# A change to a kernel

A Trainium2 kernel in raw Bass. Each change is traced through the code before it is run; then its result is given, and at the end why.

## The inputs

From the reference program:

~~~python
D_MODEL = 1024
BATCH = 1
SEQ = 256
DEPTH = 1
CTX_LEN = 256
GRID_W = 64
D_MIX = D_MODEL
RW_WIDTH = D_MIX // 2
RW_HEAD = 64
RW_HEADS = RW_WIDTH // RW_HEAD
DECAY_LORA = 64
AAA_LORA = 64
MLA_WIDTH = D_MIX - RW_WIDTH
MLA_HEADS = 8
QK_NOPE = 64
QK_ROPE = 32
QK_DIM = QK_NOPE + QK_ROPE
V_HEAD = MLA_WIDTH // MLA_HEADS
Q_LORA = 384
KV_LORA = 256
AXIS_DIM = QK_ROPE // 2
ROPE_THETA = 10000.0
Q_BLOCK = 128
NORM_EPS = 1e-6
LNX_EPS = 64e-5
ATTN_SCALE = QK_DIM ** -0.5
N_SHIFT = 3 * RW_WIDTH + 2 * DECAY_LORA + 2 * AAA_LORA
MLA_LAT = Q_LORA + KV_LORA + QK_ROPE
D_IN = N_SHIFT + RW_WIDTH + MLA_LAT + MLA_WIDTH
SPLITS = (N_SHIFT, N_SHIFT + RW_WIDTH, N_SHIFT + RW_WIDTH + MLA_LAT)
DEPTH_2 = 2
CHUNK = 64
N_META = 16
N_HEADS = 8
N_KV_HEADS = 2
HEAD_DIM = 128
KV_GROUP = N_HEADS // N_KV_HEADS
ATTN_WIDTH = N_HEADS * HEAD_DIM
IDX_HEADS = 8
IDX_DIM = 64
TOPK_MAX = 256
Q_BLOCK_2 = 64
RNN_WIDTH = D_MODEL
RNN_BLOCKS = 8
RNN_BLOCK_DIM = RNN_WIDTH // RNN_BLOCKS
def setup_inputs(seed=0):
    out = dict(first_inputs(seed))
    for name, value in second_inputs(seed + 1).items():
        if name != "x":
            out[name + "_2"] = value
    return out
def setup_inputs(seed=0):
    import zlib
    import numpy as np
    out = dict(_drawn_inputs(seed))
    spreads = {}
    factors = {'rw_w2': 7.85,
     'rw_a0': 3.393,
     'rw_kk': 3.256,
     'rw_ka': 3.158,
     'rw_lnx_g': 2.97,
     'rw_lnx_b': 4.525,
     'mla_q_norm_g': 8.0,
     'mla_kv_norm_g': 5.397,
     'mix_norm_g_2': 2.793,
     'q_norm_g_2': 8.0,
     'k_norm_g_2': 8.0,
     'rnn_ba_2': 8.0,
     'rnn_bx_2': 8.0,
     'conv_dw_b_2': 4.258,
     'conv_ln_g_2': 6.856,
     'conv_ln_b_2': 6.216,
     'ffn_norm_g_2': 4.344}
    for name, (base, spread) in spreads.items():
        noise = np.random.default_rng([zlib.crc32(name.encode()), seed]).standard_normal(out[name].shape)
        drawn = base * np.exp(spread * noise) if base else spread * noise
        out[name] = jnp.asarray(drawn.astype(out[name].dtype))
    for name, factor in factors.items():
        out[name] = (out[name] * factor).astype(out[name].dtype)
    return out
~~~

## The kernel

This version passes the check below. Parts that the changes do not touch are left out, as marked.

~~~python
from contextlib import ExitStack
import numpy as np
import concourse.bass as bass
from concourse import mybir
F32 = mybir.dt.float32
ALU = mybir.AluOpType
ACT = mybir.ActivationFunctionType
AX_X = mybir.AxisListType.X
P = 128
D = 1024
KD = D // P
TX = 256
# ... lines 13 to 22 left out
IDX_SCALE = 512 ** -0.5
TOPK = 64
BIG = 1e30
TAKEN = -3e38
LAYERS = 2
FT = 22
QUADS = FT - 2
DOWNS = 12
RING = 4
SLOT = 2048
ARENA = 39168
ADA, WIN, UQ, UKV, WO1, R1 = 0, 8, 26, 28, 29, 33
GATE_N = (10, 12, 14, 16)
ADA_ORDER = (0, 4, 1, 5, 2, 6, 3, 7)
STREAM = [*ADA_ORDER, 18, 14, 8, 15, 9, 12, 10, 13, 11, 16, 17, *range(19, 26), *range(27, 34)]
LORA, N1 = 26, 34
SHIFTS = (8, 9, 11, 13, 15, 17, 18)
PLAIN_N = 19
SHIFT_PARTS = ("abgched", *("agchebd",) * 6)
SHIFT_ORDER = (12, 13, 4, 5, 6, 7, 0, 1, 2, 3, 8, 9, 10, 11)
(QI_S, KW_S, GA_S, FF_S, DN_S, N2) = (0, 2, 17, 54, 76, 87)
NS = N2 + 1
(Q_J, K_J, XR_J, V_J, YG_J, GTR_J, GTA_J, OR_J, GTC_J, OA_J, OC_J, WO_J, MIXES) = (
    0, 4, 7, 11, 18, 22, 26, 30, 34, 38, 42, 46, 50)
# ... lines 47 to 53 stand in the diff
              for late in ({27: 4, 28: 8, 29: 3, 30: 7, 31: 5, 32: 3, 33: 4, 34: 4, 35: 1},
                           {27: 5, 28: 5, 29: 6, 30: 8, 31: 6, 32: 4, 33: 3, 34: 2})]
LSTREAM = [*range(3), *range(3, 7), 7, 13, 14, *range(9, 13), 8, 15, 16, 21, *range(17, 21), *range(22, 26),
           *range(30, 34), *range(26, 30), *range(38, 42), *range(34, 38), *range(42, 76)]
QT = [(0, META), (META, P), (META + P, P)]
KT = [(0, P), (P, P), (2 * P, T2 - 2 * P)]
KEYS = [META, META + P, T2]
def key_tiles(t):
    return [(at, min(n, KEYS[t] - at)) for at, n in KT if at < KEYS[t]]
CONST0 = [("ident", 128), ("ones", 128)]
CONST1 = [("blk", 128), ("perm32", 32), ("mcos", TX), ("msin", TX), ("mask", 256),
          ("lev", 384), ("restart", T1)]
CONST2 = [("perm128", 128), ("perm64", 128), ("cosa", T2), ("sina", T2), ("cosi", T2), ("sini", T2),
          ("adm", 3 * T2)]
PARAM1 = [("norm_g", 8), ("ada_b", 24), ("c", 16), ("mu", 28), ("w0", 8), ("a0", 8), ("kk", 4), ("ka", 4),
          ("rk", 4), ("lnx_g", 4), ("lnx_b", 4), ("q_g", 3), ("kv_g", 2), ("final_g", 8)]
PARAM2 = [("mix_g", 8), ("q_g", 1), ("k_g", 1), ("conv_w", 32), ("conv_b", 8), ("ba", 8), ("bx", 8),
          ("lam", 8), ("dw_w", 248), ("dw_b", 8), ("ln_g", 8), ("ln_b", 8), ("ffn_g", 8)]
BRANCH = {**{OR_J + f: 0 for f in range(4)}, **{OA_J + f: 1 for f in range(4)}, **{OC_J + f: 2 for f in range(4)}}
def total(spec):
    return sum(n for _, n in spec)
def place(spec, name):
    at = 0
    for known, n in spec:
# ... lines 78 to 85 left out
def build(nc, x_h, const0_h, const1_h, const2_h, param1_h, param2_h, meta_h, w1_h, w2_h, out_h):
    with ExitStack() as ctx:
# ... lines 88 to 91 left out
        PS = ctx.enter_context(nc.psum_tensor("PS", [P, 8, 512], F32))
# ... lines 93 to 99 left out
        arena = sb("arena", [P, ARENA])
# ... lines 101 to 200 left out
        TQ = cut(37752, 4, T2)
# ... lines 202 to 211 left out
        WT, VR = TQ[64:72, 3, :], SB[:, 0:2, :]
# ... lines 213 to 216 left out
        HALF = T2 // 2
# ... lines 218 to 221 left out
        CSUM = TQ[:, 1:3, :]
        TPROJ, TATT, TCNV, TMIX = (cut(at, 4, 4, HALF) for at in (20344, 7024, 24696, 0))
# ... lines 224 to 256 left out
        SCAN_COUNTS = dict(
# ... lines 258 to 261 left out
        SCAN = [dict(zip(SCAN_COUNTS, zeroed[d * len(SCAN_COUNTS):])) for d in range(2)]
# ... lines 263 to 271 left out
        def halves(h):
            return slice(64 * h, 64 * h + 64)
# ... lines 274 to 338 left out
        consts2_in, params2_in, fm_ready, fn_added, mix_in, h_made = (
            sem("consts2_in"), sem("params2_in"), sem("fm_ready"), sem("fn_added"), sem("mix_in"), sem("h_made"))
        out_in = sem("out_in")
        def counted(rows):
            return {key: i + 1 for i, key in enumerate(key for row in rows for key in row)}
        def last_parts(j, *names):
            return [(name, j) for name in names if j in MIXED]
        def f0_at(j):
            return 2 * MIXED.index(j) + 1
        def f1_at(j):
            return 2 * MIXED.index(j) + 2
        PRODUCTS = counted([[("a", j), *last_parts(j - 1, "e"), ("g", j), ("c", j), *last_parts(j - 1, "d"), ("b", j)]
                            if j in MIXED else [*last_parts(j - 1, "e"), ("f0", j), *last_parts(j - 1, "d"), ("f1", j)]
                            for j in range(MIXES)] + [last_parts(MIXES - 1, "e", "d")])
        COPIES = counted([[("a", j), *last_parts(j - 1, "e"), ("g", j), ("c", j), *last_parts(j - 1, "d")]
                          if j in MIXED else
                          [*last_parts(j - 1, "e", "d")] if j in BRANCH or j >= WO_J else
                          [*last_parts(j - 1, "e"), ("f0", j), *last_parts(j - 1, "d"), ("f1", j)]
                          for j in range(MIXES)] + [last_parts(MIXES - 1, "e", "d")])
        LAYER_COUNTS = dict(
            made=5, kept=5, gained=2 * KD, gate_scaled=2, sq=2 * KD, added=2, sums=2, root=2, normed=2 * KD, wi_made=1, wi_kept=1, v_turned=3, v_kept=3, iroped=2, logits=4,
            relu=4, relu_used=4, qk_sq=2, qk_sums=3, qk_read=3, qk_root=1, qk_normed=1, swapped=3, swap_used=3, scores=6, max=6, exp=6,
            prob=6, pt_made=6, pt_kept=6, o_made=6, o_kept=6, gate_made=2,
            gate_kept=2, up_made=2, up_kept=2, down_used=8, fold_made=12, h_added=KD, quad_part=3 * QUADS,
# ... lines 363 to 377 stand in the diff
        for shared, names in IN_ORDER.items():
            before = 0
            for name, n in names.items():
                L[name] = L[shared]
                for base in BASE:
                    base[name] = base[shared] + before
                before += n
        def slot_of(l, n):
            return R1 + l * NS + n
        def lslot(l, n, *shape):
            return shaped(ring[:, slot_of(l, n) % RING, :], *shape)
        def lslot_wait(pe, l, n):
            pe.wait_ge(slot_in[slot_of(l, n) % RING], 16 * (slot_of(l, n) // RING + 1))
            if n >= DN_S:
                pe.wait_ge(down_in[slot_of(l, n) % RING], 16 * (l * DOWNS // RING + (n - DN_S) // RING + 1))
        def first_token(l):
            return META if l == LAYERS - 1 else 0
        def rounds(l):
            return [(t, g) for t in range(3) for g in range(2) if t or l < LAYERS - 1]
        def slot_free(sp, n):
            if n < WIN:
                sp.wait_ge(tile_made, n + 1)
            elif n in GATE_N:
                sp.wait_ge(tile_made, WIN + GATE_N.index(n) + 1)
# ... lines 402 to 409 left out
            else:
# ... lines 411 to 418 left out
                elif i < FF_S:
                    j = mix_of(i)
                    sp.wait_ge(L["products"], B["products"] + PRODUCTS["d" if j in MIXED else "f1", j])
# ... lines 422 to 431 left out
        def mix_halves(l, j):
            return token_halves(l) if j >= WO_J or j in BRANCH else (slice(0, HALF), slice(HALF, T2))
        def mix_source(j):
            if j in BRANCH:
                return ((YG, None), (AT, TATT), (CVG, TCNV))[BRANCH[j]]
# ... lines 437 to 444 left out
        def plain_to(j, f):
# ... lines 446 to 449 left out
            elif j in CV_J:
                i, odd = divmod(CV_J.index(j), 2)
                f0, f1 = (CVG[:, 2 * i, :], CVG[:, 2 * i + 1, :]) if odd else (CVA[:, 2 * i, 30:], CVA[:, 2 * i + 1, 30:])
# ... lines 453 to 462 left out
        def copies(j):
            i = MIXED.index(j) % 2
            return CAU[i], CGE[j >= 12][:, i]
        def f0_free(engine, l, j):
            B = BASE[l]
            if j in MIXED:
# ... lines 469 to 475 left out
        def f1_free(engine, l, j):
            B = BASE[l]
            if j in MIXED:
# ... lines 479 to 485 left out
        def projected(engine, l, j):
            B = BASE[l]
            if j in MIXED:
                engine.wait_ge(L["mixes"], B["mixes"] + f1_at(j))
            engine.wait_ge(L["copies"], B["copies"] + COPIES["d" if j in MIXED else "f1", j])
        def plain_tokens(l, j):
            early = K_J <= j < YG_J
            return slice(0 if early else first_token(l), T2)
        def token_halves(l):
            q0 = first_token(l)
            mid = (q0 + T2) // 2
            return slice(q0, mid), slice(mid, T2)
# ... lines 498 to 517 left out
        def sync_layers(sp):
            for n in range(R1, R1 + LAYERS * NS):
# ... lines 520 to 523 left out
                else:
                    fp, ks = down_slot(i - DN_S)
                    to = ring[:, n % RING, 0:512 * len(ks)].rearrange("p (k e c) -> p k e c", e=2, c=256)
                    of = w2_h[l, DN_S + ks[0]:DN_S + ks[-1] + 1].rearrange("k p (e c) -> p k e c", e=2)
                    cols = slice(256 * fp, 256 * fp + 256)
                    sp.dma_start(to[:, :, 0, :], of[:, :, 0, cols]).then_inc(slot_in[n % RING], 16)
                    sp.dma_start(to[:, :, 1, :], of[:, :, 1, cols]).then_inc(down_in[n % RING], 16)
# ... lines 531 to 534 left out
        def tensor_layers(pe, l):
            mm = nc.tensor.matmul
            B, NW = BASE[l], slice(0, T2)
            NQ = slice(first_token(l), T2)
            def sum_parts(src, bank, nw, done):
                mm(PS[:, bank, nw], ones, src[:, nw], start=True, stop=True).then_inc(done, 1)
            def norm_sums(nth, bank, nw):
                pe.wait_ge(L["added"], B["added"] + nth + 1)
                sum_parts(SQN if nth else SQS, bank, nw, L["sums"])
# ... lines 544 to 546 left out
            for m in range(4):
# ... lines 548 to 555 left out
                if m == 0 and l == 0:
                    pe.wait_ge(fn_added, 1)
                    sum_parts(SQF, 4, slice(META, T2), fn_sums)
# ... lines 559 to 570 left out
            def operands(j):
                src, halves_of = mix_source(j)
                n0, n1 = mix_halves(l, j)
                x = src.rearrange("p (k e) t -> p k e t", e=2)
                n = n0.stop - n0.start
                return x[:, :, 0], x[:, :, 1], [halves_of[:, i, :, 0:n] for i in range(4)], n0, n1
            def banks(j):
                n = mix_halves(l, j)[0]
# ... lines 579 to 581 left out
            def summed(j, i):
                pe.wait_ge(L["summed"], B["summed"] + 4 * MIXED.index(j) + i)
            def product_a(j):
                even, _, _, n0, _ = operands(j)
                lslot_wait(pe, l, mix_slot(j))
                f0_free(pe, l, j - 2)
                product(banks(j)[0], quarters(l, mix_slot(j))[0], even[..., n0], start=True).then_inc(L["products"], 1)
            def product_g(j):
                summed(j, 1)
                f1_free(pe, l, j - 2)
                product(banks(j)[2], MS[MIXED.index(j) % 2][:, 0], operands(j)[2][0], start=True
# ... lines 593 to 603 left out
            def product_c(j):
                summed(j, 2)
                pe.wait_ge(L["copies"], B["copies"] + COPIES["a", j])
                product(banks(j)[0], MS[MIXED.index(j) % 2][:, 1], operands(j)[2][1]).then_inc(L["products"], 1)
            def product_h(j):
                _, odd, _, _, n1 = operands(j)
                summed(j, 3)
                pe.wait_ge(L["copies"], B["copies"] + COPIES["g", j])
                product(banks(j)[2], MS[MIXED.index(j) % 2][:, 2], odd[..., n1])
            def product_b(j):
                _, odd, _, n0, _ = operands(j)
                product(banks(j)[1], quarters(l, mix_slot(j))[1], odd[..., n0]).then_inc(L["products"], 1)
# ... lines 616 to 622 left out
            def logits(i):
                t, g = divmod(i, 2)
                nk = slice(0, KEYS[t + 1])
# ... lines 626 to 686 left out
                t, g = R[r]
                _, rows = QT[t]
                pe.wait_ge(L["pt_kept"], B["pt_kept"] + r + 1)
                tiles = key_tiles(t)
                for s, (_, n) in enumerate(tiles):
                    last = mm(PS[:, 4, 0:4 * rows], Vb[0:n, s, P * g:P * g + P], PT[0:n, s, :, 0:rows],
                              start=s == 0, stop=s == len(tiles) - 1)
                last.then_inc(L["o_made"], 1)
            def before(j):
                if j == 1:
                    pe.wait_ge(L["kept"], B["kept"] + 5)
                    for t in range(2):
                        last = nc.tensor.transpose(PS[:, 4, 8 * t:8 * t + 8], WT[:, META + P * t:META + P * t + P],
                                                   ident[64:72, 64:72])
                    last.then_inc(L["wi_made"], 1)
                if 2 <= j < 6:
                    logits(j - 2)
                if 8 <= j < 11:
                    head_sums(j - 8)
                if j in (GA_J, GA_J + 1):
                    gate_inputs(2 * (j - GA_J))
                if j in SCORES[:len(R)]:
                    scores(SCORES.index(j))
                if j == OR_J:
# ... lines 711 to 718 stand in the diff
                if j in (GA_J, GA_J + 1):
                    gate_inputs(2 * (j - GA_J) + 1)
                if j - 1 in SCORES[:len(R)]:
# ... lines 722 to 741 stand in the diff
                        pe.wait_ge(L["in_halves"], B["in_halves"] + 1)
# ... lines 743 to 759 stand in the diff
                    product_h(j)
                    product_b(j)
                elif j == WO_J:
                    pe.wait_ge(L["gated"], B["gated"] + 11)
                    plain(j, 0, range(6))
                    plain(j, 1, range(6))
                    pe.wait_ge(L["mix_halves"], B["mix_halves"] + 4)
                    plain(j, 0, range(6, 7))
                    plain(j, 1, range(6, 7))
                    pe.wait_ge(L["gated"], B["gated"] + 12)
                    plain(j, 0, range(7, 8))
                    plain(j, 1, range(7, 8))
                else:
                    plain(j, 0, range(4))
                    if j - 1 in MIXED:
                        product_e(j - 1)
                    plain(j, 0, range(4, 8))
                    if j - 1 in MIXED:
                        product_d(j - 1)
                    within(j)
                    plain(j, 1, range(8))
            product_e(MIXES - 1)
            product_d(MIXES - 1)
            f0_free(pe, l, MIXES - 2)
# ... lines 784 to 802 left out
            n0, n1 = token_halves(l)
            nh = n0.stop - n0.start
            def products(nth, w, sums, even, odd, ts):
                a11, a12, _, a22 = w
                a, c, b, g, e, h, d = regions(nth, nh)
                return ((a, a11, even, n0), (b, a12, odd, n0), (c, sums[1], ts[1], None), (g, sums[0], ts[0], None),
                        (e, sums[2], ts[2], None), (h, sums[3], odd, n1), (d, a22, ts[3], None))
            for j in range(QUADS):
# ... lines 811 to 820 left out
                made = products(j, quarters(l, n), [WS[j % 4][:, i] for i in range(4)], NT[:, 0::2, :], NT[:, 1::2, :],
                                [TN[:, i, :, 0:nh] for i in range(4)])
# ... lines 823 to 834 left out
            for s in range(DOWNS):
# ... lines 836 to 843 left out
                made = products(fp, quarters(l, DN_S + s), [WS[s % 4][:, i] for i in range(4)], FA[:, 0::2, :],
                                FA[:, 1::2, :], [TF[:, i, :, 0:nh] for i in range(4)])
# ... lines 846 to 860 left out
        def scalar_layers(act, l):
            a = nc.scalar.activation
            B, NW, q2l = BASE[l], slice(0, T2), q2[l]
            Q0 = first_token(l)
            NQ = slice(Q0, T2)
            def inverse_root(out, sums, n, done):
                a(out, sums, ACT.Ln, bias=EPSB, scale=1.0 / n)
                nc.scalar.drain()
                a(out, out, ACT.Exp, scale=-0.5).then_inc(done, 1)
# ... lines 870 to 878 left out
            if l == 0:
                act.wait_ge(fn_sums, 1)
                inverse_root(RSF[:, META:T2], PS[:, 4, META:T2], D, fn_root)
                act.wait_ge(mix_in, 1)
                inverse_root(RS2[:, 0, :], MIX, D, L["root"])
                act.wait_ge(h_made, 1)
            else:
                act.wait_ge(L["sums"], B["sums"] + 1)
                inverse_root(RS2[:, 0, :], PS[:, 5, NW], D, L["root"])
# ... lines 888 to 902 left out
            def width(j):
                n = mix_halves(l, j)[0]
                return n.stop - n.start
            def copy_a(j):
                act.wait_ge(L["products"], B["products"] + PRODUCTS["a", j])
                if MIXED.index(j) >= 2:
# ... lines 909 to 915 left out
            def copy_g(j):
                act.wait_ge(L["products"], B["products"] + PRODUCTS["g", j])
                if MIXED.index(j) >= 2:
# ... lines 919 to 940 left out
            def rectify(i):
                nk = slice(0, KEYS[i // 2 + 1])
# ... lines 943 to 952 left out
            def swap(b):
# ... lines 954 to 957 left out
                if b < 2:
                    last = swap_halves(TQ[:, :, NQ], Qb[:, 4 * b:4 * b + 4, NQ], 64)
                else:
                    last = swap_halves(TQ[:, 0:2, :], Kb, 64)
                last.then_inc(L["swapped"], 1)
            def open_gates(p):
                projected(act, l, CV_J[2 * p + 1])
                nc.scalar.drain()
                a(CVG[:, 2 * p:2 * p + 2, :], CVG[:, 2 * p:2 * p + 2, :], ACT.Sigmoid).then_inc(L["glu"], 1)
            def open_branch(to, j, done):
# ... lines 968 to 970 left out
                if done:
                    last.then_inc(L["gts"], 1)
# ... lines 973 to 997 left out
                a(AT[:, 4 * g:4 * g + 4, first:first + rows], PS[:, 4, 0:4 * rows].rearrange("p (j q) -> p j q", j=4),
                  ACT.Copy).then_inc(L["o_kept"], 1)
            def keep_gates(part):
                for i in range(4 * part, 4 * part + 4):
                    act.wait_ge(L["ga_made"], B["ga_made"] + i + 1)
                    to, bias = (RG, "ba") if i < 8 else (IG, "bx")
                    a(to[:, i % 8, :], PS[:, 4 + i % 4, NW], ACT.Sigmoid, bias=q2l[bias][:, i % 8:i % 8 + 1]
                      ).then_inc(L["ga_kept"], 1)
            def square(i):
                act.wait_ge(L["conv_cent"], B["conv_cent"] + 1)
                return a(CSQ[:, 4 * i:4 * i + 4, NQ], CVG[:, 4 * i:4 * i + 4, NQ], ACT.Square)
            def conv_silu(i):
                act.wait_ge(L["conv_normed"], B["conv_normed"] + 1)
                for k in range(4 * i, 4 * i + 4):
                    last = a(CVG[:, k, NQ], CVG[:, k, NQ], ACT.Silu, bias=q2l["ln_b"][:, k:k + 1],
                             scale=q2l["ln_g"][:, k:k + 1])
                return last
            def gain(j, tiles=(0, 1)):
                for k in (2 * (j - WO_J) + f for f in tiles):
                    act.wait_ge(L["mixed"], B["mixed"] + k + 1)
                    a(GH[:, k, NQ], H[:, k, NQ], ACT.Identity, scale=q2l["ffn_g"][:, k:k + 1]).then_inc(L["gained"], 1)
                    a(SQ2[:, k, NQ], H[:, k, NQ], ACT.Square).then_inc(L["sq"], 1)
            for j in range(MIXES):
                if j in (GA_J, GA_J + 1):
# ... lines 1022 to 1038 stand in the diff
                    if j >= WO_J + 2:
                        gain(j - 2, (1,))
# ... lines 1041 to 1046 stand in the diff
                        keep_d(j - 1)
                if j in (GA_J, GA_J + 1):
                    keep_gates(2 * (j - GA_J) + 1)
                if j == 0:
                    nc.scalar.drain()
                    swap_halves(KSW, KIb, 32).then_inc(L["iswap2"], 1)
                if j == 1:
                    act.wait_ge(L["wi_made"], B["wi_made"] + 1)
                    a(WI.rearrange("p t h -> p (t h)"), PS[:, 4, 0:16], ACT.Copy).then_inc(L["wi_kept"], 1)
                if 2 <= j < 6:
                    rectify(j - 2)
                if j == 5:
                    projected(act, l, Q_J + 3)
                    nc.scalar.drain()
                    for i in range(2):
                        last = a(SQ2[:, 4 * i:4 * i + 4, NQ], Qb[:, 4 * i:4 * i + 4, NQ], ACT.Square)
                    last.then_inc(L["qk_sq"], 1)
                if j == 6:
                    projected(act, l, K_J)
                    nc.scalar.drain()
                    a(KSQ, Kb, ACT.Square).then_inc(L["qk_sq"], 1)
                if j == 7:
                    open_gates(0)
                if 8 <= j < 11:
# ... lines 1071 to 1100 left out
                    for i in range(8):
                        last = a(RG[:, i, :], RG[:, i, :], ACT.Tanh, scale=CF[:, i:i + 1])
                    last.then_inc(L["decays"], 1)
                if j == 21:
                    act.wait_ge(L["i_used"], B["i_used"] + 1)
                    for i in range(2):
                        last = a(U4[:, 4 * i:4 * i + 4, :], DEC[:, 4 * i:4 * i + 4, :], ACT.Square)
                    last.then_inc(L["dec_sq"], 1)
                if j == 24:
                    act.wait_ge(L["sq_in"], B["sq_in"] + 1)
                    for i in range(2):
                        last = a(U4[:, 4 * i:4 * i + 4, :], U4[:, 4 * i:4 * i + 4, :], ACT.Sqrt)
                    last.then_inc(L["b_root"], 1)
                if j == 25:
                    projected(act, l, YG_J + 3)
                    for i in range(2):
                        last = a(YG[:, 4 * i:4 * i + 4, NQ], YG[:, 4 * i:4 * i + 4, NQ], ACT.Gelu_apprx_tanh)
                    last.then_inc(L["yg_gelu"], 1)
                if j == 28:
                    open_branch(GTS[0][:, 0:4, NQ], GTR_J + 2, False)
                    open_branch(GTS[0][:, 4:8, NQ], GTR_J + 4, True)
                if j == 31:
                    open_branch(GTS[1][:, 0:4, NQ], GTA_J + 2, False)
                if j == 34:
# ... lines 1125 to 1140 stand in the diff
            copy_e(MIXES - 1)
            keep_d(MIXES - 1)
            gain(MIXES - 1)
            act.wait_ge(L["sums"], B["sums"] + 2)
            inverse_root(RSN[:, NQ], PS[:, 4, NQ], D, L["root"])
            for i in range(2):
                act.wait_ge(L["gate_scaled"], B["gate_scaled"] + i + 1)
                a(SG[:, i, NQ], SG[:, i, NQ], ACT.Silu).then_inc(L["gate_kept"], 1)
            n0, n1 = token_halves(l)
            nh = n0.stop - n0.start
            for j in range(QUADS):
                act.wait_ge(L["quad_part"], B["quad_part"] + 3 * j + 1)
                a(CA[:, j % 2, 0:nh], regions(j, nh)[0], ACT.Copy).then_inc(L["quad_copied"], 1)
                if j % 2 == 0:
                    act.wait_ge(L["quad_read"], B["quad_read"] + j + 1)
                    a(SGH[:, :, 0:nh], GR[:, 1:5, 0:nh], ACT.Silu).then_inc(L["silu_kept"], 1)
            for fp in range(4):
                act.wait_ge(L["fold_made"], B["fold_made"] + 3 * fp + 1)
                a(CA[:, fp % 2, 0:nh], regions(fp, nh)[0], ACT.Copy).then_inc(L["fold_copied"], 1)
        def add_tiles(v, out, tiles, half):
            v.tensor_tensor(half, tiles[:, 0:4], tiles[:, 4:8], ALU.add)
            v.drain()
            v.tensor_tensor(half[:, 0:2], half[:, 0:2], half[:, 2:4], ALU.add)
            v.drain()
            return v.tensor_tensor(out, half[:, 0], half[:, 1], ALU.add)
        def weight_sums(e, w, to):
# ... lines 1167 to 1169 left out
            e.tensor_tensor(to[:, 2], a11, a21, ALU.subtract)
            e.drain()
            e.tensor_tensor(to[:, 1], to[:, 0], a11, ALU.subtract)
            e.drain()
            return e.tensor_tensor(to[:, 3], a12, to[:, 1], ALU.subtract)
        def token_sums(e, even, odd, to, n0, n1):
            nh = n0.stop - n0.start
            to = to[..., 0:nh]
            e.tensor_tensor(to[:, 0], even[..., n1], even[..., n0], ALU.subtract)
            e.tensor_tensor(to[:, 2], odd[..., n1], even[..., n1], ALU.subtract)
            e.drain()
            e.tensor_tensor(to[:, 1], odd[..., n1], to[:, 0], ALU.subtract)
            e.drain()
            return e.tensor_tensor(to[:, 3], odd[..., n0], to[:, 1], ALU.subtract)
        def vector_layers(dve, l):
# ... lines 1185 to 1187 left out
            B, NW, q2l = BASE[l], slice(0, T2), q2[l]
            Q0 = first_token(l)
            NQ = slice(Q0, T2)
# ... lines 1191 to 1198 left out
            def open_tiles(lo, hi):
                dve.wait_ge(L["glu"], B["glu"] + hi // 2)
# ... lines 1201 to 1268 left out
            front, back = slice(0, HALF), slice(HALF, T2)
            tt(TPROJ[:, 0], x[:, :, 0, back], x[:, :, 0, front], ALU.subtract)
            tt(TPROJ[:, 2], x[:, :, 1, back], x[:, :, 0, back], ALU.subtract).then_inc(L["in_halves"], 1)
# ... lines 1272 to 1284 left out
            def sum_f0(j):
                n0 = mix_halves(l, j)[0]
                n = n0.stop - n0.start
# ... lines 1288 to 1294 left out
            def sum_f1(j):
                n0 = mix_halves(l, j)[0]
                n = n0.stop - n0.start
# ... lines 1298 to 1300 left out
            def scores_of(i):
                t, g = divmod(i, 2)
                nk = slice(0, KEYS[t + 1])
# ... lines 1304 to 1311 left out
            def largest(t, lo, hi):
                nk = slice(0, KEYS[t + 1])
# ... lines 1314 to 1336 left out
            def rotate(b):
# ... lines 1338 to 1341 left out
                tt(TQ[:, 0:n, nw], TQ[:, 0:n, nw], over(sina[:, nw], n), ALU.mult)
                tt(to, to, over(cosa[:, nw], n), ALU.mult)
                dr()
                tt(to, to, TQ[:, 0:n, nw], ALU.add).then_inc(L["swap_used"], 1)
# ... lines 1346 to 1370 left out
            n0, n1 = token_halves(l)
            nh = n0.stop - n0.start
            tmp = TMP[:, :, 0:nh].rearrange("p (f n) t -> p f n t", f=2)
            def halved(x):
                return x[:, :, NQ].rearrange("p f (n t) -> p f n t", n=2)
            def gate(j):
                b, fp = BRANCH[j], (j - OR_J) % 4
                dve.wait_ge(L["gts"], B["gts"] + b + 1)
                gates, to = GTS[b % 2][:, 2 * fp:2 * fp + 2], MG[:, 2 * fp:2 * fp + 2]
                if j in MIXED:
                    dve.wait_ge(L["copies"], B["copies"] + COPIES["d", j])
                    gates, to, made, part = halved(gates), halved(to), tmp, tmp
                else:
                    dve.wait_ge(L["products"], B["products"] + PRODUCTS["f1", j])
                    gates, to, made = gates[:, :, NQ], to[:, :, NQ], PS[:, 2 * (j % 2):2 * (j % 2) + 2, NQ]
                    part = TMP.rearrange("p (f n) t -> p f (n t)", f=2)[:, :, 0:T2 - Q0]
                dr()
                if b == 0:
                    tt(to, made, gates, ALU.mult).then_inc(L["gated"], 1)
                else:
                    tt(part, made, gates, ALU.mult)
                    dr()
                    tt(to, to, part, ALU.add).then_inc(L["gated"], 1)
            def merge_sums(fp):
                dr()
                token_sums(v, MG[:, 2 * fp, :], MG[:, 2 * fp + 1, :], TMIX[:, :, fp], n0, n1
                           ).then_inc(L["mix_halves"], 1)
            done = 0
# ... lines 1399 to 1426 stand in the diff
                    gate(j - 1)
                if j == 2:
                    dve.wait_ge(L["wi_kept"], B["wi_kept"] + 1)
                    ts(WI, WI, IDX_SCALE, None, ALU.mult)
                    dr()
                if j == 3:
                    scores_of(0)
                if j == 4:
                    scores_of(1)
                if j == 5:
                    scores_of(2)
                    largest(0, 0, 2)
                if j == 6:
                    scores_of(3)
                    largest(0, 2, 4)
                if j == 7:
                    largest(0, 4, 8)
                if j == 8:
                    largest(1, 0, 3)
                if j == 12:
                    normalise()
                if 9 <= j < 13:
                    short_conv(j - 9)
                if 13 <= j < 16:
# ... lines 1451 to 1473 left out
                if j == ATT_SUM_J[l]:
                    dve.wait_ge(L["o_kept"], B["o_kept"] + len(R))
                    x = AT.rearrange("p (k e) t -> p k e t", e=2)
                    token_sums(v, x[:, :, 0], x[:, :, 1], TATT, n0, n1).then_inc(L["att_halves"], 1)
                if j - 1 in MIXED:
# ... lines 1479 to 1489 left out
            tt(MG[:, 6, NQ], MG[:, 6, NQ], part[:, 0], ALU.add).then_inc(L["mix_halves"], 1)
# ... lines 1491 to 1499 left out
            for j in range(WO_J, MIXES):
                for f in range(2):
                    h = H[:, 2 * (j - WO_J) + f, NQ]
                    if j not in MIXED:
# ... lines 1504 to 1519 left out
            for i in range(2):
                dve.wait_ge(L["gate_made"], B["gate_made"] + i + 1)
                tt(SG[:, i, NQ], PS[:, i, NQ], RSN[:, NQ], ALU.mult).then_inc(L["gate_scaled"], 1)
                if i == 0:
# ... lines 1524 to 1527 left out
                    token_sums(v, x[:, :, 0], x[:, :, 1], TN, n0, n1).then_inc(L["halves_made"], 1)
# ... lines 1529 to 1540 left out
            def combine(nth, to, copied, made):
                cb, ge, hd = sums_of(nth, nh)
                to, u = to[:, :, 0:nh], UU[:, :, 0:nh]
                dr()
                dve.wait_ge(*copied)
                tt(to[:, 0:2], cb, over(CA[:, nth % 2, 0:nh], 2), ALU.add)
# ... lines 1547 to 1554 left out
            for j in range(QUADS):
# ... lines 1556 to 1559 left out
                else:
                    dr()
                    dve.wait_ge(L["silu_kept"], B["silu_kept"] + j // 2 + 1)
                    tt(FA[:, j + 1:j + 3, NQ].rearrange("p f (n t) -> p f n t", n=2),
                       UP[:, 1:5, 0:nh].rearrange("p (f n) t -> p f n t", f=2),
                       SGH[:, :, 0:nh].rearrange("p (f n) t -> p f n t", f=2), ALU.mult).then_inc(L["fa_made"], 1)
            for fp in range(4):
# ... lines 1567 to 1570 left out
                for f in range(2):
                    h = H[:, 2 * fp + f, NQ].rearrange("p (n t) -> p n t", n=2)
                    tt(h, h, GR[:, 1 + 2 * f:3 + 2 * f, 0:nh], ALU.add).then_inc(L["h_added"], 1)
        def pool_layers(pool, l):
            g = nc.gpsimd
            B = BASE[l]
            NQ = slice(first_token(l), T2)
            n0, n1 = token_halves(l)
# ... lines 1579 to 1585 left out
            def mix_sums(i):
                j = MIXED[i]
# ... lines 1588 to 1590 left out
                if i >= 2:
                    pool.wait_ge(L["products"], B["products"] + PRODUCTS["b", MIXED[i - 2]])
                g.tensor_tensor(to[:, 0], w21, w22, ALU.add).then_inc(L["summed"], 1)
                g.drain()
                g.tensor_tensor(to[:, 1], to[:, 0], w11, ALU.subtract).then_inc(L["summed"], 1)
                g.drain()
                g.tensor_tensor(to[:, 2], w12, to[:, 1], ALU.subtract).then_inc(L["summed"], 1)
                g.tensor_tensor(w21, w11, w21, ALU.subtract).then_inc(L["summed"], 1)
            def back_halves(x, to, a, b, done):
                n = a.stop - a.start
                g.drain()
                g.tensor_tensor(to[:, 1, :, 0:n], x[:, :, 1, b], to[:, 0, :, 0:n], ALU.subtract)
                g.drain()
                g.tensor_tensor(to[:, 3, :, 0:n], x[:, :, 1, a], to[:, 1, :, 0:n], ALU.subtract).then_inc(done, 1)
# ... lines 1605 to 1610 left out
            for i, j in enumerate(MIXED):
                if i == 0:
                    pool.wait_ge(L["in_halves"], B["in_halves"] + 1)
                    back_halves(pairs(NT), TPROJ, slice(0, HALF), slice(HALF, T2), L["in_others"])
                mix_sums(i)
            pool.wait_ge(L["gate_made"], B["gate_made"] + 1)
            for p in range(FT // 2):
# ... lines 1618 to 1622 left out
                token_sums(g, FA[:, 2 * p, :], FA[:, 2 * p + 1, :], TF[:, :, p], n0, n1).then_inc(L["fa_halves"], 1)
# ... lines 1624 to 1628 left out
        def heads(c):
            return slice(CH * c, CH * c + CH)
# ... lines 1631 to 2059 left out
        def _(pe):
# ... lines 2061 to 2075 left out
            def mod_rows(n, bank):
                for k in range(KD):
                    o = slice(32 * (k % 4), 32 * (k % 4) + 32)
# ... lines 2079 to 2114 left out
            even, odd, front, back = ht[:, :, 0], ht[:, :, 1], slice(0, TX), slice(TX, T1)
# ... lines 2116 to 2150 left out
            def shift_slot(s):
# ... lines 2152 to 2158 left out
                part(s, "a", x, w11, even[..., front], start=True)
                if s == 0:
                    part(s, "b", y[:, front], w12, odd[..., front], start=True)
# ... lines 2162 to 2174 left out
                part(s, "h", y[:, back], sums[:, 2], odd[..., back])
# ... lines 2176 to 2180 left out
                if s:
                    part(s, "b", y[:, front], w12, odd[..., front])
# ... lines 2183 to 2197 left out
            for n in range(PLAIN_N, UQ):
                slot_wait(pe, n)
                for f in range(2):
# ... lines 2201 to 2224 left out
                    for k in range(KD):
# ... lines 2226 to 2228 left out
                        else:
                            o = slice(32 * (k % 4), 32 * (k % 4) + 32)
# ... lines 2231 to 2347 left out
        def _(act):
            a = nc.scalar.activation
            def inverse_root(out, sums, n, e, done):
                a(out, sums, ACT.Ln, bias=EPSN[:, e:e + 1], scale=1.0 / n)
                nc.scalar.drain()
                last = a(out, out, ACT.Exp, scale=-0.5)
                if done is not None:
                    last.then_inc(done, 1)
# ... lines 2356 to 2365 left out
            for n in range(ADA, WIN):
                if n == 2:
                    act.wait_ge(sums_ready, 1)
                    inverse_root(RS1, PS[:, 4, :], D, 0, root_ready)
# ... lines 2370 to 2422 left out
            for i, (rows, width, dst, func) in WIN_TILES.items():
# ... lines 2424 to 2437 left out
                if i == 25:
                    act.wait_ge(lat_sums, 1)
                    a(MT1[:, 0, 0:TX], PS[:, 4, 0:TX], ACT.Ln, bias=EPSN[:, 0:1], scale=1.0 / 384)
                    inverse_root(MT1[:, 1, :], PS[:, 5, :], 256, 0, None)
                    a(MT1[:, 0, 0:TX], MT1[:, 0, 0:TX], ACT.Exp, scale=-0.5).then_inc(lat_root, 1)
            def keep_queries(i, to, of, first):
                return a(QM[to, first::4, :], PS[of, i, :].rearrange("p (g t) -> p g t", g=2), ACT.Copy)
            quad = [slice(32 * i, 32 * i + 32) for i in range(4)]
            act.wait_ge(mq_made, 1)
            keep_queries(0, slice(0, 96), slice(0, 96), 0)
# ... lines 2448 to 2495 left out
            inverse_root(TA[:, :, 0:TX], PS[:, 4:8, 0:TX], CH, 1, pn_root)
# ... lines 2497 to 2506 left out
        def _(pool):
            g = nc.gpsimd
            def shift_sums(s):
# ... lines 2510 to 2517 left out
                g.tensor_tensor(to[:, 1], to[:, 0], w11, ALU.subtract).then_inc(shift_summed, 1)
                g.drain()
                g.tensor_tensor(to[:, 2], w12, to[:, 1], ALU.subtract).then_inc(shift_summed, 1)
                g.tensor_tensor(w21, w11, w21, ALU.subtract).then_inc(shift_summed, 1)
# ... lines 2522 to 2560 left out
        def _(dve):
# ... lines 2562 to 2588 left out
            def modulation(p):
                tiles = slice(2 * p, 2 * p + 2)
# ... lines 2591 to 2612 left out
            even, odd, front, back = ht[:, :, 0], ht[:, :, 1], slice(0, TX), slice(TX, T1)
            tt(STS[0], even[..., back], even[..., front], ALU.subtract).then_inc(h_ready, 1)
            dve.wait_ge(root_ready, 9)
            dr()
            tt(STS[1], odd[..., back], STS[0], ALU.subtract).then_inc(h_ready, 1)
            tt(STS[2], odd[..., back], even[..., back], ALU.subtract).then_inc(h_ready, 1)
            dr()
            tt(STS[3], odd[..., front], STS[1], ALU.subtract).then_inc(h_ready, 1)
# ... lines 2621 to 2627 left out
            def shift(j):
# ... lines 2629 to 2631 left out
                for e in range(2):
                    dr()
                    to = SH[:, i, :].rearrange("p (b t) -> p b t", b=2)[:, :, 1 - e:TX - e]
                    of = u.rearrange("p (b t) -> p b t", b=2)[:, :, e:TX - 1 + e]
                    last = stt(to, of, mu[:, e, i:i + 1], to, ALU.mult, ALU.add)
# ... lines 2637 to 2670 left out
            r = slice(64, 96)
# ... lines 2672 to 2732 left out
            for c in (0, 2):
                pair = slice(c, c + 2)
# ... lines 2735 to 2795 left out
def layout_first(v):
# ... lines 2797 to 2803 left out
    win = np.concatenate([w[:, :2976], np.zeros((D, 96), w.dtype), w[:, 2976:]], 1)
# ... lines 2805 to 2811 left out
def layout_layer(v, l):
# ... lines 2813 to 2823 left out
    kiwi = np.concatenate([ki, wi, np.zeros((D, 184), w.dtype)], 1)
    paired = lambda a, b: np.stack([slots(a), slots(b)], 1).reshape(-1, P, SLOT)
    gates = np.stack([g("rnn_wa"), g("rnn_wx")], 0).transpose(2, 0, 1, 3).reshape(1, P, SLOT)
    down = g("w_ffn_down").reshape(11, 2, P, D).transpose(0, 2, 1, 3).reshape(11, P, SLOT)
    stream = np.concatenate([slots(qi), slots(kiwi), slots(q), slots(k), slots(vv), slots(xr),
                             paired(cv[:, :D], cv[:, D:]), gates, slots(yg), slots(gt), slots(g("w_o_rnn")),
# ... lines 2830 to 2833 left out
def kernel(**inputs):
# ... lines 2835 to 2855 left out
    return out.transpose(2, 1, 0).reshape(1, TX, D)
~~~

## The check

Each version is built for the chip and then run in the instruction-level simulator with its race detector on. The run must end, and the outputs must be finite and agree with the reference within bounds. A version can fail by a data race, a semaphore race, a deadlock, NaN or inf, wrong values, a read of memory that it has not written, or a refusal by the build. The simulator fills memory that was never written with NaN and refuses most reads of bytes that still belong to an earlier tile.

## Change 1, to the kernel above

~~~diff
--- before.py
+++ after.py
@@ -47,7 +47,7 @@
 CV_J = (5, 6, 12, 13, 14, 15, 16, 17)
 GA_J = 14
 SCORES = (17, 20, 23, 26, 29, 32)
-CONV_SUM_J, ATT_SUM_J = (36, 37), (35, 33)
+CONV_SUM_J, ATT_SUM_J = 36, (35, 33)
 MIXED = [*range(2, 8), 9, 11, 12, 15, 18, 21, 24, 27, 35, *range(OA_J, OC_J + 3), *range(WO_J + 1, MIXES)]
 CONV_STEPS = [{8: 3, 9: 2, 10: 2, 11: 2, 13: 3, 14: 1, 15: 2, 16: 6, 17: 4, 18: 6,
                19: 4, 20: 3, 21: 4, 22: 3, 23: 3, 24: 4, 25: 1, 26: 1, **late}
@@ -363,15 +363,15 @@
             quad_read=QUADS, silu_kept=QUADS // 2, quad_copied=QUADS, fold_copied=4, fa_made=QUADS // 2, halves_made=1, fa_halves=FT // 2,
             even_sums=(QUADS + DOWNS) // 2, odd_sums=(QUADS + DOWNS) // 2,
             products=len(PRODUCTS), copies=len(COPIES), mixes=2 * len(MIXED), gated=12, mixed=KD, summed=4 * len(MIXED), ga_made=16, ga_kept=16,
-            glu=4, gts=3, lam_act=2, lam_dve=2, i_swaps=2, rnn_dve=4, rnn_act=4, conv_in=2, conv_sums=2, conv_dve=2, conv_act=3,
-            pool_halves=1, dve_halves=11)
+            glu=4, gts=3, lam_act=2, lam_dve=2, i_swaps=2, rnn_dve=4, rnn_act=4, conv_in=2, conv_sums=2, conv_dve=2, conv_act=4,
+            pool_halves=1, dve_halves=15)
         IN_ORDER = dict(
             lam_act=dict(lam_exp=1, lam_ln=1), lam_dve=dict(lam_one=1, coef=1), i_swaps=dict(iswap=1, iswap2=1),
             rnn_dve=dict(u4=1, i_used=1, sq_in=1, rnn_over=1), rnn_act=dict(decays=1, dec_sq=1, b_root=1, yg_gelu=1),
             conv_in=dict(conv_sum_in=1, conv_sq_in=1), conv_sums=dict(conv_sum=1, conv_sq_sum=1),
-            conv_dve=dict(conv_cent=1, conv_normed=1), conv_act=dict(conv_sq=1, conv_root=1, conv_out=1),
+            conv_dve=dict(conv_cent=1, conv_normed=1), conv_act=dict(conv_sq=1, conv_root=1, conv_out=2),
             pool_halves=dict(in_others=1),
-            dve_halves=dict(in_halves=1, att_halves=1, conv_halves=4, mix_halves=5))
+            dve_halves=dict(in_halves=1, att_halves=1, conv_halves=8, mix_halves=5))
         L = dict(zip(LAYER_COUNTS, zeroed))
         BASE = [{name: l * n + (SPENT[i] if i < len(SPENT) else 0) for i, (name, n) in enumerate(LAYER_COUNTS.items())}
                 for l in range(LAYERS)]
@@ -711,8 +711,11 @@
                     pe.wait_ge(L["rnn_over"], B["rnn_over"] + 1)
                 if j == OA_J:
                     pe.wait_ge(L["o_kept"], B["o_kept"] + len(R))
+                if j == CONV_SUM_J + 2:
+                    pe.wait_ge(L["conv_sq_in"], B["conv_sq_in"] + 1)
+                    sum_parts(CSUM[:, 1], 5, NQ, L["conv_sq_sum"])
                 if j == OC_J:
-                    pe.wait_ge(L["conv_out"], B["conv_out"] + 1)
+                    pe.wait_ge(L["conv_out"], B["conv_out"] + 2)
             def within(j):
                 if j == V_J + 2:
                     turn_values()
@@ -722,20 +725,17 @@
                     turn_weights(SCORES.index(j - 1))
                 if j - 2 in SCORES[:len(R)]:
                     attend(SCORES.index(j - 2))
-                if j == CONV_SUM_J[l]:
+                if j == CONV_SUM_J:
                     pe.wait_ge(L["o_kept"], B["o_kept"] + len(R))
                     pe.wait_ge(L["conv_sum_in"], B["conv_sum_in"] + 1)
                     sum_parts(CSUM[:, 0], 4, NQ, L["conv_sum"])
-                if j == CONV_SUM_J[l] + 2:
-                    pe.wait_ge(L["conv_sq_in"], B["conv_sq_in"] + 1)
-                    sum_parts(CSUM[:, 1], 5, NQ, L["conv_sq_sum"])
             pe.wait_ge(L["kept"], B["kept"] + 4)
             for j in range(MIXES):
                 before(j)
                 if j in MIXED:
                     product_a(j)
                     if j == OC_J + 1:
-                        pe.wait_ge(L["conv_halves"], B["conv_halves"] + 3)
+                        pe.wait_ge(L["conv_halves"], B["conv_halves"] + 7)
                     if j - 1 in MIXED:
                         product_e(j - 1)
                     if j == MIXED[0]:
@@ -743,17 +743,17 @@
                     if j == OA_J:
                         pe.wait_ge(L["att_halves"], B["att_halves"] + 1)
                     if j == OC_J:
-                        pe.wait_ge(L["conv_halves"], B["conv_halves"] + 1)
+                        pe.wait_ge(L["conv_halves"], B["conv_halves"] + 5)
                     if j == WO_J + 1:
                         pe.wait_ge(L["mix_halves"], B["mix_halves"] + 5)
                     product_g(j)
                     if j == MIXED[0]:
                         pe.wait_ge(L["in_others"], B["in_others"] + 1)
                     if j == OC_J:
-                        pe.wait_ge(L["conv_halves"], B["conv_halves"] + 2)
+                        pe.wait_ge(L["conv_halves"], B["conv_halves"] + 6)
                     product_c(j)
                     if j == OC_J + 1:
-                        pe.wait_ge(L["conv_halves"], B["conv_halves"] + 4)
+                        pe.wait_ge(L["conv_halves"], B["conv_halves"] + 8)
                     if j - 1 in MIXED:
                         product_d(j - 1)
                     within(j)
@@ -1022,17 +1022,13 @@
                     keep_gates(2 * (j - GA_J))
                 if j in MIXED:
                     copy_a(j)
-                    if j == CONV_SUM_J[l] + 1:
-                        square(0)
-                    if j == CONV_SUM_J[l] + 4:
+                    if j == CONV_SUM_J + 4:
                         conv_silu(1).then_inc(L["conv_out"], 1)
                     if j - 1 in MIXED:
                         copy_e(j - 1)
                     if j >= WO_J + 2:
                         gain(j - 2, (0,))
                     copy_g(j)
-                    if j == CONV_SUM_J[l] + 1:
-                        square(1).then_inc(L["conv_sq"], 1)
                     copy_c(j)
                     if j - 1 in MIXED:
                         keep_d(j - 1)
@@ -1041,6 +1037,9 @@
                 else:
                     if j - 1 in MIXED:
                         copy_e(j - 1)
+                    if j == CONV_SUM_J + 1:
+                        square(0)
+                        square(1).then_inc(L["conv_sq"], 1)
                     if j not in BRANCH and j < WO_J:
                         keep_plain(j, 0)
                     if j - 1 in MIXED:
@@ -1125,16 +1124,13 @@
                     open_branch(GTS[1][:, 4:8, NQ], GTA_J + 4, True)
                 if j == 36:
                     open_branch(GTS[0][:, 0:4, NQ], GTC_J + 2, False)
+                if j == CONV_SUM_J + 2:
+                    act.wait_ge(L["conv_sq_sum"], B["conv_sq_sum"] + 1)
+                    inverse_root(TQ[:, 0, NQ], PS[:, 5, NQ], D, L["conv_root"])
                 if j == 38:
                     open_branch(GTS[0][:, 4:8, NQ], GTC_J + 4, True)
-                if j == CONV_SUM_J[l] + 1 and j not in MIXED:
-                    square(0)
-                    square(1).then_inc(L["conv_sq"], 1)
-                if j == CONV_SUM_J[l] + 2:
-                    act.wait_ge(L["conv_sq_sum"], B["conv_sq_sum"] + 1)
-                    inverse_root(TQ[:, 0, NQ], PS[:, 5, NQ], D, L["conv_root"])
-                if j == CONV_SUM_J[l] + 3:
-                    conv_silu(0)
+                if j == CONV_SUM_J + 3:
+                    conv_silu(0).then_inc(L["conv_out"], 1)
                 if j not in MIXED and j not in BRANCH and j < WO_J:
                     keep_plain(j, 1)
             gain(MIXES - 2)
@@ -1399,28 +1395,30 @@
             for j in range(1, WO_J):
                 if j - 1 in SCORES[:len(R)]:
                     weigh(SCORES.index(j - 1))
-                if j == CONV_SUM_J[l]:
+                if j == CONV_SUM_J:
                     add_tiles(v, CSUM[:, 0, NQ], CVG[:, :, NQ], CSQ[:, 0:4, NQ]).then_inc(L["conv_sum_in"], 1)
-                if j == CONV_SUM_J[l] + 1:
+                if j == CONV_SUM_J + 1:
                     dve.wait_ge(L["conv_sum"], B["conv_sum"] + 1)
                     stt(CVG[:, :, NQ], over(PS[:, 4, NQ], 8), -1.0 / D, CVG[:, :, NQ], ALU.mult, ALU.add
                         ).then_inc(L["conv_cent"], 1)
-                if j == CONV_SUM_J[l] + 2:
+                if j == CONV_SUM_J + 2:
                     dve.wait_ge(L["conv_sq"], B["conv_sq"] + 1)
                     add_tiles(v, CSUM[:, 1, NQ], CSQ[:, :, NQ], CSQ[:, 0:4, NQ]).then_inc(L["conv_sq_in"], 1)
-                if j == CONV_SUM_J[l] + 3:
+                if j == CONV_SUM_J + 3:
                     dve.wait_ge(L["conv_root"], B["conv_root"] + 1)
                     tt(CVG[:, :, NQ], CVG[:, :, NQ], over(TQ[:, 0, NQ], 8), ALU.mult).then_inc(L["conv_normed"], 1)
-                if j == CONV_SUM_J[l] + 4:
-                    dve.wait_ge(L["conv_out"], B["conv_out"] + 1)
+                if j == CONV_SUM_J + 4:
                     x = CVG.rearrange("p (k e) t -> p k e t", e=2)
-                    even, odd, to = x[:, :, 0], x[:, :, 1], [TCNV[:, i, :, 0:nh] for i in range(4)]
-                    tt(to[0], even[..., n1], even[..., n0], ALU.subtract).then_inc(L["conv_halves"], 1)
-                    dr()
-                    tt(to[1], odd[..., n1], to[0], ALU.subtract).then_inc(L["conv_halves"], 1)
-                    tt(to[2], odd[..., n1], even[..., n1], ALU.subtract).then_inc(L["conv_halves"], 1)
-                    dr()
-                    tt(to[3], odd[..., n0], to[1], ALU.subtract).then_inc(L["conv_halves"], 1)
+                    for i in range(2):
+                        of = slice(2 * i, 2 * i + 2)
+                        even, odd, to = x[:, of, 0], x[:, of, 1], [TCNV[:, k, of, 0:nh] for k in range(4)]
+                        dve.wait_ge(L["conv_out"], B["conv_out"] + i + 1)
+                        tt(to[0], even[..., n1], even[..., n0], ALU.subtract).then_inc(L["conv_halves"], 1)
+                        dr()
+                        tt(to[1], odd[..., n1], to[0], ALU.subtract).then_inc(L["conv_halves"], 1)
+                        tt(to[2], odd[..., n1], even[..., n1], ALU.subtract).then_inc(L["conv_halves"], 1)
+                        dr()
+                        tt(to[3], odd[..., n0], to[1], ALU.subtract).then_inc(L["conv_halves"], 1)
                 if j - 1 in MIXED:
                     sum_f0(j - 1)
                 elif j - 1 in BRANCH:
~~~

### Trace

Step 1. Hunks in order.
- `CONV_SUM_J` goes from (36, 37) to 36. Layer 0 keeps its place; layer 1 moves one mix earlier.
- Counts: `conv_act` 3 to 4, `dve_halves` 11 to 15. In `IN_ORDER`, `conv_out` goes to 2 and `conv_halves` to 8.
- Tensor `before`: the square sum (bank 5, `CSUM[:, 1]`) enters at j=38. The OC_J wait becomes `conv_out` +2.
- Tensor `within`: the mean sum stays at j=36 in bank 4; the square sum leaves.
- Tensor loop: `conv_halves` waits 1, 2, 3, 4 become 5, 6, 7, 8.
- Scalar: both `square` calls sit in the unmixed branch at j=37 before `keep_plain(37, 0)`. The root at 38 precedes `open_branch`. `conv_silu(0)` now increments.
- Vector: constant places, and the `TCNV` sums are split into two passes of two pair indices.

Step 2. Place constants. From the tuple, OR_J=30, GTC_J=34, OA_J=38, OC_J=42, WO_J=46. `MIXED` holds 35, 38 to 44 and 47 to 49; 36 and 37 are absent. Is each moved block reached? `square` sits in the `else` of `if j in MIXED`, and j=37 takes it in both layers. `conv_silu(1)` sits in the mixed branch at 40, which is mixed. The mean sum is in `within(36)`, called by the unmixed path. All are emitted once per layer.

Step 3. Counts. Scalar increments run in the order conv_sq 1, conv_root 1, conv_out 2, total 4, matching `conv_act=4`. Vector: in_halves 1, att_halves 1 (j=35 or 33), conv_halves 8 (j=40), mix_halves 5. Gates of branch 2 come no earlier than j=43, so the order holds and the total is 15. `base[name] = base[shared] + before` derives the offsets, so layer 1 moves consistently.

Step 4. Values of `conv_halves`. Pass i=0 increments to 1 (to[0]), 2 (to[1]), 3 (to[2]), 4 (to[3]). Pass i=1 gives 5, 6, 7, 8 in the same order. `product_g(42)` reads `TCNV[:, 0]` over all four pairs and needs 5, which it waits for. `product_c(42)` reads to[1] and waits 6. `product_e(42)`, issued at j=43, reads to[2] and follows wait 7. `product_d(42)` follows wait 8. VectorE is a strict FIFO according to the Trainium skill's TensorE page, and the increments are attached to the instructions. Each threshold covers both passes.

Step 5. Shapes and hazards of the split. `x` is [P, 4, 2, T2]; `x[:, of, 0]` with `of` = 0:2 or 2:4 is [P, 2, T2], cut to nh by n0 or n1. `TCNV[:, k, of, 0:nh]` is [P, 2, nh]. These match. to[1] reads to[0] after `dr()`, and to[3] reads to[1] after a second `dr()`. Pass 1 touches other pairs.

Step 6. Does pass 0 read finished data? Pairs 0:2 are tiles 0 to 3, written by `conv_silu(0)`, whose last instruction carries the increment; the pass waits for 1. Pairs 2:4 are tiles 4 to 7 from `conv_silu(1)`, and pass 1 waits for 2. At PE j=42, +2 covers both before `product_a(42)` reads CVG.

Step 7. Could the new PE place close a cycle? PE in `before(38)` waits conv_sq_in, which comes from vector j=38. That waits conv_sq, from scalar j=37 before `keep_plain(37, 0)`. Scalar there waits conv_cent, from vector j=37, which waits conv_sum, from PE `within(36)`, already issued. Scalar's j=36 work needs PE j=36, product_e/d(35) and, through `projected` in `open_branch`, vector's `sum_f1(35)`. Vector j=36 does `add_tiles` before `sum_f0(35)`, so PE's wait on conv_sum_in does not depend on later PE work. The chain ends.

Step 8. The later part. Scalar at the end of j=38 waits conv_sq_sum, which PE issued before `product_a(38)`. Scalar's copies of 38 need PE products a, g, c of 38, and those follow the sum. Vector j=39 waits conv_root before `sum_f0(38)`. PE `product_a(40)` needs `f0_free(38)`, so it needs scalar 39's `keep_d(38)`. Scalar end of 39 runs `conv_silu(0)` after conv_normed, which vector 39 issues before its sums. Vector 40 pass 1 waits for scalar after `copy_a(40)`, which needs PE a(40) and sums of 38, both earlier. This is the wait the old code also had at the same scalar point.

Step 9. PSUM. Bank 4 is last read by attention copies; the `o_kept` wait precedes the mean sum at 36. Bank 5 gets the square sum in `before(38)`. Gates use `2 * (j % 2)`, banks 0 to 3. `banks(j)` is left out, so its banks cannot be confirmed. In layer 0 the move is only a few matmuls, all in PE order. Vector reads bank 4 at 37 after conv_sum; scalar reads bank 5 after conv_sq_sum.

Step 10. CSQ. Vector uses CSQ[:, 0:4] as scratch at 36, and `square` writes it after conv_cent, later on vector than those reads. `add_tiles` at 38 waits conv_sq. Ordered.

Step 11. Layer 1 moving to 36: are the convolution taps finished? The base steps total 54, and late entries total 39 for each layer, 93 both. Layer 1's last steps are at j=34 and layer 0's at 35, so both end before 36.

Step 12. Does layer 1's `add_tiles` see the last CVG write without a drain? The first op reads CVG directly with no `dr()` before it in the printed block. The Trainium skill's VectorE page warns that back-to-back read-after-write on one engine is not safe. In layer 0 the j=35 attention `token_sums`, with its drains, stands in the loop before j=36. In old layer 1, sums of 35 ran first. Now, in layer 1, nothing printed separates the j=34 steps from j=36. The tap body, and any drain at its end or in lines 1451 to 1473, is left out. This stays open and is the one real exposure.

Step 13. Storage shared by CSQ or TCNV. CSQ's address is left out. Layer 0 already wrote it at 36, with attention ending at j=34; layer 1's four rounds end at j=28 and its `o_kept` wait is at 33. TCNV pass 0 starts after conv_root, which follows all PE work of mix 37, so readers of earlier contents on PE are finished.

Step 14. Weighing. Counts, thresholds, shapes and the wait graph hold. The riskiest new access is the PE read of `TCNV[:, 0]` at OC_J, closed by the wait for `conv_halves` +5. The residual doubt is the missing visible drain before layer 1's mean sum, which would surface as a data race. The forecast is a pass.

Verdict before the run: it passes the check (chance of passing: 77 in 100).

### Result

The version passed the check. It also gave the right result on a Trainium2 chip.

## Why change 1 passed

A near version failed with a data race:

~~~text
RaceCondition: Single-core race (core 0)
WRITE(arena) without proper synchronization with prior op WRITE(arena) which is DVE instruction #1747, but this WRITE is only synchronized with DVE instructions through #1746.
Prior Instruction I-16692 : DVE TensorTensor wait:S[zeroed67]>=4 out=[dt.float32@arena_set+11416:[[39168, 128], [272, 4], [1, 256]]] in=[dt.float32@arena_set+11416:[[39168, 128], [272, 4], [1, 256]], dt.float32@arena_set+12504:[[39168, 128], [272, 4], [1, 256]]] op=AluOpType.add 
[cut]
~~~

From that version to this one:

~~~diff
--- before.py
+++ after.py
@@ -364,5 +364,5 @@
             even_sums=(QUADS + DOWNS) // 2, odd_sums=(QUADS + DOWNS) // 2,
             products=len(PRODUCTS), copies=len(COPIES), mixes=2 * len(MIXED), gated=12, mixed=KD, summed=4 * len(MIXED), ga_made=16, ga_kept=16,
-            glu=4, gts=3, lam_act=2, lam_dve=2, i_swaps=2, rnn_dve=4, rnn_act=4, conv_in=2, conv_sums=2, conv_dve=2, conv_act=3,
+            glu=4, gts=3, lam_act=2, lam_dve=2, i_swaps=2, rnn_dve=4, rnn_act=4, conv_in=2, conv_sums=2, conv_dve=2, conv_act=4,
             pool_halves=1, dve_halves=15)
         IN_ORDER = dict(
~~~

The easiest place to break is the carry of a shared semaphore into layer 1. `BASE` is built from `l * n`, so `n` must equal the increments that one layer makes. In `conv_act` these are one `conv_sq`, one `conv_root` and, since `conv_silu(0)` now increments as well, two `conv_out`: four in all. This version has `conv_act=4`.

The near version kept `conv_act=3`. Apart from any `SPENT` offset (not printed), layer 1's `conv_sq` wait then asks for 3 + 1 = 4, which layer 0's last `conv_out` already gives. The vector engine can enter the second `add_tiles` before layer 1's `square` calls have run. The message fits: a DVE add waits for `S[zeroed67]>=4`. Its output at 11416 is also its first input, and its second input lies 4 × 272 further on, at 12504: the four lower and four upper tiles of `CSQ`, with the 256 tokens of layer 1. The unnamed later writer, ordered only through DVE #1746, is likely a scalar `square`, which waits only for `conv_cent`.

With 4 per layer the threshold is 5, which only layer 1's own `square(1)` can supply. The rule comes from the code's `BASE` and `IN_ORDER`; the message shows the result of breaking it.

The trace in hindsight. The forecast was right. Step 3 decided it: four `conv_act` increments and fifteen `dve_halves` per layer both recount correctly, and step 10's order depends on that.

Step 12, "nothing printed separates the j=34 steps from j=36", holds on the printed code: 34 is in neither `MIXED` nor `BRANCH`, and layer 1's attention sums stand at j=33, so no printed drain runs at j=35. Any drain stands in the left-out lines; the race detector reported no race there.

Step 8, "the wait the old code also had at the same scalar point", is false for layer 1: it was at j=41 and is now at 40.

Steps 8, 9 and 13 leaned on left-out bodies or addresses: `f0_free`, `banks` and `CSQ`. The pass settles these for the checker, and the chip gave the right result.

To carry over. When a stage adds an increment to a semaphore that several names and layers share, recount all its increments per layer against the constant that sets the next layer's base. Then work out the next layer's first wait in numbers.
